# A change to a kernel

A Trainium2 kernel in Tile for eight cores. Each change is traced through the code before it is run; then its result is given, and at the end why.

## The inputs

From the reference program:

~~~python
D_MODEL = 1024
BATCH = 1
SEQ = 1024
DEPTH = 1
CONV_WIDTH = D_MODEL // 2
CONV_KERNEL = 31
N_HEADS = 8
HEAD_DIM = 64
ATT_WIDTH = N_HEADS * HEAD_DIM
N_BRANCH = 2
D_FF = -(-8 * D_MODEL // (3 * 256)) * 256
IN_COLS = 2 * CONV_WIDTH + 3 * ATT_WIDTH + N_BRANCH * D_MODEL
Q_BLOCK = 128
EPS = 1e-6
kernel_name = "hybrid_conformer_stickbreaking_block"
_drawn_inputs = setup_float32
def setup_float32(seed: int = 0) -> dict:
    key = jax.random.key(0)
    ks = jax.random.split(key, 20)
    D = D_MODEL
    return {
        "x": _normal(ks[0], (BATCH, SEQ, D), 1.0),
        "c": _normal(ks[1], (BATCH, D), 1.0),
        "ada_w": _normal(ks[2], (DEPTH, D, 6 * D), D ** -0.5),
        "ada_b": _normal(ks[3], (DEPTH, 6 * D), 0.02),
        "pre_mix_g": 1.0 + _normal(ks[4], (DEPTH, D), 0.02),
        "post_mix_g": 1.0 + _normal(ks[5], (DEPTH, D), 0.02),
        "pre_ffn_g": 1.0 + _normal(ks[6], (DEPTH, D), 0.02),
        "post_ffn_g": 1.0 + _normal(ks[7], (DEPTH, D), 0.02),
        "w_in": _normal(ks[8], (DEPTH, D, IN_COLS), D ** -0.5),
        "conv_w": _normal(ks[9], (DEPTH, CONV_KERNEL, CONV_WIDTH), CONV_KERNEL ** -0.5),
        "conv_b": _normal(ks[10], (DEPTH, CONV_WIDTH), 0.02),
        "conv_ln_g": 1.0 + _normal(ks[11], (DEPTH, CONV_WIDTH), 0.02),
        "conv_ln_b": _normal(ks[12], (DEPTH, CONV_WIDTH), 0.02),
        "w_conv_out": _normal(ks[13], (DEPTH, CONV_WIDTH, D), CONV_WIDTH ** -0.5),
        "w_att_out": _normal(ks[14], (DEPTH, ATT_WIDTH, D), ATT_WIDTH ** -0.5),
        "w_o": _normal(ks[15], (DEPTH, D, D), D ** -0.5),
        "w_ffn_in": _normal(ks[16], (DEPTH, D, 2 * D_FF), D ** -0.5),
        "w_ffn_out": _normal(ks[17], (DEPTH, D_FF, D), D_FF ** -0.5),
    }
def setup_float32(seed=0):
    import zlib
    import numpy as np
    out = dict(_drawn_inputs(seed))
    spreads = {}
    factors = {'pre_mix_g': 4.644,
     'post_mix_g': 4.761,
     'pre_ffn_g': 4.712,
     'post_ffn_g': 23.298,
     'conv_b': 6.61,
     'conv_ln_g': 25.892,
     'conv_ln_b': 26.178}
    for name, (base, spread) in spreads.items():
        noise = np.random.default_rng([zlib.crc32(name.encode()), seed]).standard_normal(out[name].shape)
        drawn = base * np.exp(spread * noise) if base else spread * noise
        out[name] = __import__('jax').numpy.asarray(drawn.astype(out[name].dtype))
    for name, factor in factors.items():
        out[name] = (out[name] * factor).astype(out[name].dtype)
    return out
def setup_inputs():
    return {k: jnp.asarray(v).astype(jnp.bfloat16) for k, v in setup_float32(0).items()}
~~~

## The kernel

This version passes the check below.

~~~python
from contextlib import ExitStack
from concourse import bass, mybir
from concourse.alu_op_type import AluOpType as ALU
from concourse.masks import make_identity
AF = mybir.ActivationFunctionType
BF = mybir.dt.bfloat16
F32 = mybir.dt.float32
I32 = mybir.dt.int32
GR = [list(range(8))]
EPS = 1e-6
NEG = -239616.0
ALLC = ("core_a", "core_b", "hbm")
def input_shard_spec():
    return {"ada_w": (None, ALLC, None), "c": (None, ALLC)}
def kernel(tc, ins, outs):
    nc = tc.nc
    es = ExitStack()
    pe, dve, act, pool_e, sp = nc.tensor, nc.vector, nc.scalar, nc.gpsimd, nc.sync
    SYNC = mybir.DependencyInfo(mybir.DependencyClass.Sync, mybir.DependencyReason.DATA)
    sb = es.enter_context(tc.sbuf_pool(name="sb", bufs=1))
    ps = es.enter_context(tc.psum_pool(name="ps", bufs=1))
    def T(name, shape, dt=BF, pool=None, **kw):
        return (pool or sb).tile(shape, dt, name=name, **kw)
    def P(shape, dt=F32, tag="mm", bufs=4, name=None):
        return ps.tile(shape, dt, name=name or tag, tag=tag, bufs=bufs)
    mod1 = T("mod1", [128, 8, 16], F32)
    mod2 = T("mod2", [128, 8, 32], F32)
    hA = [T(f"hA{h}", [128, 8, 8, 64]) for h in range(2)]
    h2A = [T(f"h2A{h}", [128, 8, 8, 64]) for h in range(2)]
    gR = [[T(f"gR{h}{i}", [128, 8, 64]) for i in range(2)] for h in range(2)]
    cR = [T(f"cR{h}", [128, 4, 64]) for h in range(2)]
    oR = [T(f"oR{h}", [128, 4, 64]) for h in range(2)]
    aR = [T(f"aR{h}", [128, 22, 64]) for h in range(2)]
    dsts = [mod1[:], mod2[:]] + [t[:] for t in hA + h2A + cR + oR + aR] + [t[:] for g in gR for t in g]
    NS = 24
    cc = es.enter_context(tc.collective(replica_groups=GR, shared_outs=dsts, sems=NS))
    nsem = [0]
    def bc(dst, src, **kw):
        i = nsem[0]
        nsem[0] += 1
        inc = cc.remote_dma_broadcast_einops(dst, src, remote_sem=cc.sems[i], **kw)
        cc.wait_inc(cc.sems[i], inc, acquire=[dst])
    early = tc.sbuf_pool(name="early", bufs=1)
    ep = early.__enter__()
    es.enter_context(tc.manual_schedule())
    pid = sp.partition_id()
    c1 = T("c1", [1, 128])
    act.dma_start(out=c1[:], in_=ins["c"][:, :])
    ada1 = T("ada1", [128, 2048], pool=ep)
    act.dma_start(out=ada1[:], in_=ins["ada_w"][0][:, 0:2048])
    prm = T("prm", [56, 128])
    act.dma_start(out=prm[0:48, :], in_=ins["ada_b"][0].rearrange("(k p) -> k p", p=128))
    act.dma_start(out=prm[48:56, :], in_=ins["pre_mix_g"][0].rearrange("(k p) -> k p", p=128))
    warm = T("warm", [128, 512])
    dve.memset(warm[:], 0.0)
    act.activation(warm[:, 0:1], warm[:, 0:1], AF.Sigmoid)
    xh = T("xh", [128, 2, 512])
    for d in range(2):
        sp.dma_start(out=xh[64 * d:64 * d + 64], in_=ins["x"][0].rearrange("(h t) c -> t h c", h=2)[bass.ds(pid * 64, 64), :, d * 512:(d + 1) * 512])
    W = ins["w_in"][0].rearrange("(k p) c -> p k c", p=128)
    wi = T("wi", [128, 8, 576], pool=ep)
    WSEG = ((1024, 64, 0), (1536, 64, 64), (2048, 64, 128), (0, 64, 192), (512, 64, 256), (2560, 128, 320), (3584, 128, 448))
    def load_w(i):
        base, n, o = WSEG[i]
        return sp.dma_start(out=wi[:, :, o:o + n], in_=W[:, :, bass.ds(pid * n + base, n)])
    def gate(dma, key):
        tc.add_manual_dep(dma.ins, marks[key].ins.name, SYNC, reason="pace")
    marks = {}
    ident = T("ident", [128, 128])
    make_identity(nc, ident[:])
    mask = T("mask", [128, 128])
    pool_e.memset(mask[:], NEG)
    pool_e.affine_select(out=mask[:], in_=mask[:], compare_op=ALU.is_ge, fill=0.0, base=0, pattern=[[1, 128]], channel_multiplier=-1)
    id2 = T("id2", [128, 64])
    dve.tensor_tensor(id2[:], ident[:, 0:64], ident[:, 64:128], ALU.add)
    pairM = T("pairM", [128, 2, 64], F32)
    dve.tensor_copy(pairM[:], id2[:].unsqueeze(1).to_broadcast([128, 2, 64]))
    ones = T("ones", [128, 128])
    dve.memset(ones[:], 1.0)
    onesd = T("onesd", [128, 128])
    dve.memset(onesd[:], 1.0 / 512)
    identf = T("identf", [64, 64], F32)
    pool_e.tensor_copy(identf[:], ident[0:64, 0:64])
    zer = T("zer", [128, 1024])
    pool_e.memset(zer[:], 0.0)
    U2 = T("U2", [128, 1056])
    pool_e.memset(U2[:], 0.0)
    Rb = [T(f"Rb{i}", [128, 1032]) for i in range(2)]
    for r in Rb:
        pool_e.memset(r[:], 1.0)
    def rsqrt_cols(ss, p, n, m=1):
        w = T("rw", [128, 2], F32, tag="rw", bufs=4)
        y = T("ry", [128, 2], F32, tag="ry", bufs=4)
        t = T("rt", [128, 2], F32, tag="rt", bufs=4)
        w, y, t = w[:p, 0:m], y[:p, 0:m], t[:p, 0:m]
        dve.tensor_scalar(w, ss, -0.5 / n, -0.5 * EPS, ALU.mult, ALU.add)
        dve.tensor_scalar(y.bitcast(I32), w.bitcast(I32), -0.5, 519526879.0, ALU.mult, ALU.add)
        for _ in range(2):
            if m == 1:
                dve.scalar_tensor_tensor(t, y, w, y, ALU.mult, ALU.mult)
            else:
                dve.tensor_tensor(t, y, y, ALU.mult)
                dve.tensor_tensor(t, t, w, ALU.mult)
            dve.scalar_tensor_tensor(y, t, 1.5, y, ALU.add, ALU.mult)
        return y
    junk = T("junk", [128, 512])
    def sq_sum(src, ss):
        act.activation(junk[:], src, AF.Square, accum_out=ss)
    def pair_rstd(ss, m=1):
        sm = P([128, 8], tag="sm", bufs=1)
        pe.matmul(sm[:, 0:m], lhsT=pairM[:].rearrange("p a b -> p (a b)"), rhs=ss, start=True, stop=True)
        return rsqrt_cols(sm[:, 0:m], 128, 1024, m)
    def to_T(xs):
        tr = P([128, 4, 2, 64], BF, tag="tr", bufs=1)
        for kk in range(4):
            pe.transpose(tr[:, kk].rearrange("p d t -> p (d t)"), xs[:, kk * 128:(kk + 1) * 128], ident[:])
        t = T("xT", [128, 4, 2, 64], tag="xT", bufs=2)
        act.activation(t[:], tr[:], AF.Copy)
        return t
    def affine_T(t, A, B, dst):
        for k in range(8):
            d, kk = k // 4, k % 4
            if k in (2, 4, 6):
                i = act.activation(dst[:, k, :], t[:, kk, d, :], AF.Identity, bias=B[:, k:k + 1], scale=A[:, k:k + 1])
            else:
                i = dve.tensor_scalar(dst[:, k, :], t[:, kk, d, :], A[:, k:k + 1], B[:, k:k + 1], ALU.mult, ALU.add)
        return i
    cps = P([128, 2], BF, tag="sm", bufs=1)
    pe.transpose(cps[:, 0:1], c1[:], ident[0:1, 0:1])
    csg = T("csg", [128, 1], F32)
    act.activation(csg[:], cps[:, 0:1], AF.Sigmoid)
    cT = T("cT", [128, 1])
    dve.tensor_tensor(cT[:], cps[:, 0:1], csg[:], ALU.mult)
    def modvec(ada, nch, dst, nm):
        mp = P([128, 32], tag="sm", bufs=1)
        for j in range(nch):
            pe.matmul(mp[:, j:j + 1], lhsT=ada[:, j * 128:(j + 1) * 128], rhs=cT[:], start=True, stop=True)
        m = T(nm, [128, nch], F32)
        marks[nm] = dve.tensor_copy(m[:], mp[:, 0:nch])
        bc(dst[:], m[:], repeat="R p f -> S p R f")
    def modsum(src, o, n):
        dve.tensor_reduce(md[:, o:o + n], src[:].rearrange("p r m -> p m r"), mybir.AxisListType.X, ALU.add)
        dve.tensor_tensor(md[:, o:o + n], md[:, o:o + n], pT[:, o:o + n], ALU.add)
    modvec(ada1, 16, mod1, "mo1")
    load_w(0)
    ssx = T("ssx", [128, 2], F32)
    sq_sum(xh[:, 0, :], ssx[:, 0:1])
    junk2 = T("junk2", [128, 512], pool=ep)
    dve.scalar_tensor_tensor(junk2[:], xh[:, 1, :], 1.0, xh[:, 1, :], ALU.mult, ALU.mult, accum_out=ssx[:, 1:2])
    rs = pair_rstd(ssx[:], 2)
    pps = P([128, 56], BF, tag="ys", bufs=1)
    pe.transpose(pps[:], prm[:], ident[0:56, 0:56])
    pT = T("pT", [128, 80], F32)
    trx = []
    for h in range(2):
        xs = T(f"xs1{h}", [128, 512], pool=ep)
        dve.tensor_scalar(xs[:], xh[:, h, :], rs[:, h:h + 1], 0.0, ALU.mult, ALU.add)
        trx.append(to_T(xs))
        if h == 0:
            act.activation(pT[:, 0:56], pps[:], AF.Copy)
    for i in (1, 2, 3, 4):
        gate(load_w(i), "mo1")
    pr2 = T("pr2", [40, 128])
    dve.memset(pr2[:], 0.0)
    for i, n in enumerate(["post_mix_g", "pre_ffn_g", "post_ffn_g"]):
        sp.dma_start(out=pr2[8 * i:8 * i + 8, :], in_=ins[n][0].rearrange("(k p) -> k p", p=128))
    for i, n in enumerate(["conv_ln_g", "conv_ln_b"]):
        sp.dma_start(out=pr2[24 + 4 * i:28 + 4 * i, :].rearrange("f (r p) -> f r p", r=8),
                     in_=ins[n][0].rearrange("(r f p) -> f r p", f=4, p=16))
    for i in range(2):
        sp.dma_start(out=pr2[32:33, 64 * i:64 * i + 64], in_=ins["conv_b"][0:1, bass.ds(pid * 64, 64)])
    cw = T("cw", [16, 2, 64])
    dve.memset(cw[:], 0.0)
    sp.dma_start(out=cw[0:15], in_=ins["conv_w"][0][0:30].rearrange("(i two) c -> i two c", two=2)[:, :, bass.ds(pid * 64, 64)])
    sp.dma_start(out=cw[15:16, 0, :], in_=ins["conv_w"][0][30:31, bass.ds(pid * 64, 64)])
    md = T("md", [128, 48], F32)
    modsum(mod1, 0, 16)
    A1 = T("A1", [128, 8], F32)
    dve.scalar_tensor_tensor(A1[:], md[:, 8:16], 1.0, pT[:, 48:56], ALU.add, ALU.mult)
    for h in range(2):
        ht = T(f"hT{h}", [128, 8, 64])
        marks["hT", h] = affine_T(trx[h], A1, md[:, 0:8], ht)
        bc(hA[h][:], ht[:], repeat="R p k t -> S p R k t")
    for i in (5, 6):
        gate(load_w(i), ("hT", 1))
    wps = P([128, 512], bufs=2)
    for i in range(9):
        w_ = pe.matmul(wps[:], lhsT=warm[:, 0:128], rhs=warm[:], start=True, stop=True)
        if i == 0:
            gate(w_, ("hT", 0))
    Dg = T("Dg", [128, 16, 64])
    cpar = T("cpar", [128, 16], F32)
    def conv_params():
        cwp = P([128, 64], BF, tag="sm", bufs=1)
        pe.transpose(cwp[:, 0:16], cw[:].rearrange("i a c -> i (a c)"), ident[0:16, 0:16])
        pe.transpose(cwp[:, 16:56], pr2[:], ident[0:40, 0:40])
        cwT = T("cwT", [128, 16])
        dve.tensor_copy(cwT[:], cwp[:, 0:16])
        dve.tensor_copy(pT[:, 56:80], cwp[:, 16:40])
        dve.tensor_copy(cpar[:, 0:9], cwp[:, 40:49])
        dve.tensor_tensor(Dg[:], id2[:].unsqueeze(1).to_broadcast([128, 16, 64]), cwT[:, 0:16].unsqueeze(2).to_broadcast([128, 16, 64]), ALU.mult)
    AD = ins["ada_w"][0]
    ada2 = T("ada2", [128, 4096], pool=ep)
    wco = T("wco", [128, 4, 1024])
    wao = T("wao", [128, 4, 1024])
    wo = T("wo", [128, 8, 1024])
    wf = T("wf", [128, 8, 704])
    wfoA = T("wfoA", [128, 9, 1024])
    wfo = [wfoA[:, F, :] for F in range(9)]
    FI = ins["w_ffn_in"][0].rearrange("(k p) c -> p k c", p=128)
    FO = ins["w_ffn_out"][0].rearrange("(r f p) c -> f r p c", f=22, p=16)
    WO = ins["w_o"][0].rearrange("(k p) c -> p k c", p=128)
    loads = []
    def ld(dst, src):
        loads.append(lambda: sp.dma_start(out=dst, in_=src))
    for i in range(4):
        ld(ada2[:, 1024 * i:1024 * i + 1024], AD[:, 2048 + 1024 * i:3072 + 1024 * i])
    for t, n in ((wco, "w_conv_out"), (wao, "w_att_out")):
        src = ins[n][0].rearrange("(r f p) c -> f r p c", f=4, p=16)
        for f in range(4):
            ld(t[:, f, :], src[f])
    for k in range(8):
        ld(wo[:, k, :], WO[:, k, :])
    for k in range(4):
        for i in range(2):
            ld(wf[:, 2 * k:2 * k + 2, 352 * i:352 * i + 352], FI[:, 2 * k:2 * k + 2, bass.ds(pid * 352 + 2816 * i, 352)])
    for F in range(9):
        ld(wfo[F], FO[F])
    def pace(inst, n=1):
        for _ in range(n):
            if loads:
                d = loads.pop(0)()
                tc.add_manual_dep(d.ins, inst.ins.name, SYNC, reason="pace")
    qT = T("qT", [64, 1024])
    kT = T("kT", [64, 1024])
    vt = T("vt", [128, 8, 64])
    def mm8(out, w, c0, c1, src, n=1):
        for k in range(8):
            i = pe.matmul(out, lhsT=w[:, k, c0:c1], rhs=src[:, :, k, :], start=k == 0, stop=k == 7)
            if k % 4 == 3:
                pace(i, n)
            if k == 3:
                yield
        return i
    def proj_qk(h, n=1):
        p = P([128, 512], bufs=2)
        yield from mm8(p[:], wi, 0, 128, hA[h], n)
        act.activation(qT[:, h * 512:(h + 1) * 512], p[0:64, :], AF.Copy)
        act.activation(kT[:, h * 512:(h + 1) * 512], p[64:128, :], AF.Copy)
        yield
    def proj_v(h, n=1):
        p = P([128, 4, 64], bufs=2)
        for b in range(4):
            for k in range(8):
                for g in range(2):
                    i = pe.matmul(p[64 * g:64 * g + 64, b, :], lhsT=hA[h][:, 2 * b + g, k, :], rhs=wi[:, k, 128:192], start=k == 0, stop=k == 7)
        pace(i, n)
        dve.tensor_copy(vt[:, 4 * h:4 * h + 4, :], p[:])
    def proj_u(h, n=1):
        p = P([128, 512], bufs=2)
        yield from mm8(p[:], wi, 192, 320, hA[h], n)
        sg = T("usg", [64, 512], tag="usg", bufs=1)
        act.activation(sg[:], p[64:128, :], AF.Sigmoid)
        o = 30 + h * 512
        dve.tensor_tensor(U2[0:64, o:o + 512], p[0:64, :], sg[:], ALU.mult)
        dve.tensor_copy(U2[64:128, o - 1:o + 511], U2[0:64, o:o + 512])
        yield
    def proj_g(h, i, n=1):
        p = P([128, 512], bufs=2)
        yield from mm8(p[:], wi, 320 + 128 * i, 448 + 128 * i, hA[h], n)
        gs = T(f"gS{h}{i}", [128, 512], pool=ep)
        act.activation(gs[:], p[:], AF.Sigmoid)
        bc(gR[h][i][:], gs[:], rearrange="R p (S t) -> S p R t", sizes=dict(t=64))
        yield
    def conv(h):
        p = P([128, 256], bufs=2)
        for i in range(16):
            for g in range(2):
                c0 = h * 512 + g * 256 + 2 * i
                m = pe.matmul(p[64 * g:64 * g + 64, :], lhsT=Dg[:, i, :], rhs=U2[:, c0:c0 + 256], start=i == 0, stop=i == 15)
        pace(m, 2)
        cs = T("cS", [64, 512], tag="cS", bufs=2)
        for g in range(2):
            act.activation(cs[:, g * 256:(g + 1) * 256], p[64 * g:64 * g + 64, :], AF.Identity, bias=cpar[64 * g:64 * g + 64, 8:9])
        bc(cR[h][:], cs[:], rearrange="R (f p) (S t) -> S (R p) f t", sizes=dict(p=16, t=64))
    nbt, bet, aTt, ot = {}, {}, {}, {}
    def att_z(b):
        L = (b + 1) * 128
        nb = T("nb", [128, 1024], F32, tag="nb", bufs=2)
        be = T("be", [128, 1024], tag="be", bufs=2)
        for s0 in range(0, L, 512):
            w = min(512, L - s0)
            z = P([128, 512], tag="z", bufs=2)
            last = s0 + w == L
            pe.matmul(z[:, 0:w], lhsT=qT[:, b * 128:(b + 1) * 128], rhs=kT[:, s0:s0 + w], start=True, stop=not last)
            if last:
                pe.matmul(z[:, w - 128:w], lhsT=ident[:], rhs=mask[:], start=False, stop=True)
            act.activation(nb[:, s0:s0 + w], z[:, 0:w], AF.Sigmoid, scale=-0.125)
            act.activation(be[:, s0:s0 + w], z[:, 0:w], AF.Sigmoid, scale=0.125)
        r = Rb[b % 2]
        dve.tensor_tensor_scan(r[:, 2:L + 1][:, ::-1], nb[:, 1:L][:, ::-1], zer[:, 1:L], 1.0, ALU.mult, ALU.add)
        dve.tensor_tensor(be[:, 0:L], be[:, 0:L], r[:, 2:L + 2], ALU.mult)
        bet[b] = be
    def att_tr(b):
        L = (b + 1) * 128
        tr = P([128, 1024], BF, tag="tr", bufs=1)
        for j in range(b + 1):
            pe.transpose(tr[:, j * 128:(j + 1) * 128], bet[b][:, j * 128:(j + 1) * 128], ident[:])
        aTt[b] = T("aT", [128, 1024], tag="aT", bufs=2)
        act.activation(aTt[b][:, 0:L], tr[:, 0:L], AF.Copy)
    def att_av(b):
        h = b // 4
        if b % 4 == 0:
            ot[h] = P([64, 512], tag="o", bufs=1)
        for j in range(b + 1):
            pe.matmul(ot[h][:, (b % 4) * 128:(b % 4 + 1) * 128], lhsT=vt[:, j, :], rhs=aTt[b][:, j * 128:(j + 1) * 128], start=j == 0, stop=j == b)
        if b % 4 == 3:
            os_ = T("oS", [64, 512], tag="oS", bufs=2)
            act.activation(os_[:], ot[h][:], AF.Copy)
            bc(oR[h][:], os_[:], rearrange="R (f p) (S t) -> S (R p) f t", sizes=dict(p=16, t=64))
    x2 = [T(f"x2{h}", [128, 512], F32) for h in range(2)]
    ggb = []
    def ln(h, res):
        u = cR[h]
        sm = P([128, 64], tag="sm", bufs=1)
        for f in range(4):
            pe.matmul(sm[:], lhsT=onesd[:], rhs=u[:, f, :], start=f == 0, stop=f == 3)
        xc = T("xc", [128, 4, 64], F32, tag="xc", bufs=2)
        dve.tensor_tensor(xc[:], u[:], sm[:].unsqueeze(1).to_broadcast([128, 4, 64]), ALU.subtract)
        sq = T("sq", [128, 4, 64], tag="sq", bufs=1)
        act.activation(sq[:], xc[:], AF.Square)
        yield
        sm = P([64, 1], tag="sm", bufs=1)
        for f in range(4):
            pe.matmul(sm[:], lhsT=sq[:, f, :], rhs=ones[:, 0:1], start=f == 0, stop=f == 3)
        rs = rsqrt_cols(sm[:], 64, 512)
        yield
        sm = P([128, 64], tag="sm", bufs=1)
        pe.matmul(sm[:], lhsT=rs.to_broadcast([64, 128]), rhs=identf[:], start=True, stop=True)
        dve.tensor_tensor(xc[:], xc[:], sm[:].unsqueeze(1).to_broadcast([128, 4, 64]), ALU.mult)
        yl = T("yl", [128, 4, 64], tag="yl", bufs=1)
        for f in range(4):
            dve.tensor_scalar(yl[:, f, :], xc[:, f, :], cpar[:, f:f + 1], cpar[:, 4 + f:5 + f], ALU.mult, ALU.add)
        sg = T("ysg", [128, 4, 64], tag="ysg", bufs=1)
        act.activation(sg[:], yl[:], AF.Sigmoid)
        uc = T("uc", [128, 4, 64], tag="uc", bufs=2)
        dve.tensor_tensor(uc[:], yl[:], sg[:], ALU.mult)
        res.append(uc)
        yield
    def branch(h, i, wt, r, res):
        p = P([128, 8, 64], tag="ys", bufs=1)
        for m in range(8):
            for f in range(4):
                j = pe.matmul(p[:, m, :], lhsT=wt[:, f, m * 128:(m + 1) * 128], rhs=r[:, f, :], start=f == 0, stop=f == 3)
            if m == 3:
                yield
        pace(j)
        m_ = T(f"mg{i}", [128, 8, 64], tag=f"mg{i}", bufs=2)
        dve.tensor_tensor(m_[:], p[:], gR[h][i][:], ALU.mult)
        res.append(m_)
        yield
    def ystage(h, mm):
        mg = T("mg", [128, 8, 64], tag="mg", bufs=1)
        dve.tensor_tensor(mg[:], mm[0][:], mm[1][:], ALU.add)
        yo = P([128, 512], tag="ys", bufs=1)
        for k in range(8):
            for d in range(2):
                j = pe.matmul(yo[64 * d:64 * d + 64, :], lhsT=mg[:, k, :], rhs=wo[:, k, d * 512:(d + 1) * 512], start=k == 0, stop=k == 7)
        pace(j)
        ss = T("ss", [128, 1], F32, tag="ss", bufs=4)
        sq_sum(yo[:], ss[:])
        yg = T("yg", [128, 512], F32, tag="yg", bufs=1)
        dve.tensor_tensor(yg[:], yo[:], ggb[0][:], ALU.mult)
        yield
        rs = pair_rstd(ss[:])
        dve.scalar_tensor_tensor(x2[h][:], yg[:], rs, xh[:, h, :], ALU.mult, ALU.add)
        ss = T("ss", [128, 1], F32, tag="ss", bufs=4)
        sq_sum(x2[h][:], ss[:])
        yield
        rs = pair_rstd(ss[:])
        xs = T("xs2", [128, 512], tag="xs2", bufs=1)
        dve.tensor_scalar(xs[:], x2[h][:], rs, 0.0, ALU.mult, ALU.add)
        yield
        tr = to_T(xs)
        ht = T(f"h2T{h}", [128, 8, 64])
        affine_T(tr, A2, md[:, 24:32], ht)
        bc(h2A[h][:], ht[:], repeat="R p k t -> S p R k t")
        yield
    def go(*gs):
        for g in gs:
            if callable(g):
                g()
            elif isinstance(g, tuple):
                g[0](*g[1:])
            else:
                next(g, None)
    qk0, u0, ga0, gb0 = proj_qk(0, 1), proj_u(0, 2), proj_g(0, 0, 2), proj_g(0, 1, 2)
    qk1, u1, ga1, gb1 = proj_qk(1, 1), proj_u(1), proj_g(1, 0), proj_g(1, 1)
    ucs, mgs = [[], []], [[], []]
    L0, L1 = ln(0, ucs[0]), ln(1, ucs[1])
    go(qk0, qk0, (proj_v, 0), (att_z, 0), (att_z, 1), (conv_params,), u0, u0, (att_z, 2), (att_tr, 0), (att_tr, 1))
    go(ga0, (att_z, 3), ga0, (att_av, 0), (att_av, 1), (conv, 0), (att_tr, 2), gb0, (att_tr, 3), gb0, (att_av, 2))
    modvec(ada2, 32, mod2, "mo2")
    go((att_av, 3))
    go(qk1, qk1, L0, (proj_v, 1), (att_z, 4), L0, u1, L0, u1)
    modsum(mod2, 16, 32)
    A2 = T("A2", [128, 8], F32)
    dve.scalar_tensor_tensor(A2[:], md[:, 32:40], 1.0, pT[:, 64:72], ALU.add, ALU.mult)
    for i, (m0, g0) in enumerate(((16, 56), (40, 72))):
        g = T(f"gg{i}", [128, 8])
        dve.tensor_tensor(g[:], md[:, m0:m0 + 8], pT[:, g0:g0 + 8], ALU.mult)
        p = P([128, 512], tag="sm", bufs=1)
        for d in range(2):
            for kk in range(4):
                pe.matmul(p[64 * d:64 * d + 64, kk * 128:(kk + 1) * 128], lhsT=g[:, 4 * d + kk:4 * d + kk + 1].to_broadcast([128, 64]), rhs=ident[:], start=True, stop=True)
        gb = T(f"ggb{i}", [128, 512])
        act.activation(gb[:], p[:], AF.Copy)
        ggb.append(gb)
    yc0 = branch(0, 0, wco, ucs[0][0], mgs[0])
    ya0 = branch(0, 1, wao, oR[0], mgs[0])
    go(yc0, (att_z, 5), yc0, (att_tr, 4), ya0, ya0, (att_av, 4))
    Y0 = ystage(0, mgs[0])
    go((conv, 1), (att_z, 6), Y0, (att_tr, 5), ga1, Y0, (att_av, 5), ga1, L1, Y0, (att_z, 7), (att_tr, 6), gb1, L1, Y0, (att_av, 6), gb1, L1)
    yc1 = branch(1, 0, wco, ucs[1][0], mgs[1])
    go(yc1, yc1, (att_tr, 7))
    early.__exit__(None, None, None)
    lp = es.enter_context(tc.sbuf_pool(name="late", bufs=1, reuse_waits="tile"))
    wfoB = T("wfoB", [128, 13, 1024], pool=lp)
    for F in range(9, 22):
        wfo.append(wfoB[:, F - 9, :])
        ld(wfo[F], FO[F])
    go((att_av, 7))
    def ffn_in(h):
        for m, M in enumerate((128, 128, 96)):
            pg = P([128, 512], bufs=2)
            yield from mm8(pg[0:M, :], wf, m * 128, m * 128 + M, h2A[h], 2)
            yield
            pu = P([128, 512], tag="z", bufs=2)
            yield from mm8(pu[0:M, :], wf, 352 + m * 128, 352 + m * 128 + M, h2A[h], 2)
            sg = T("fsg", [128, 512], tag="fsg", bufs=2)
            act.activation(sg[0:M], pg[0:M, :], AF.Sigmoid)
            dve.tensor_tensor(sg[0:M], pg[0:M, :], sg[0:M], ALU.mult)
            a = T(f"aS{m}", [128, 512], pool=lp, tag=f"aS{m}", bufs=1)
            dve.tensor_tensor(a[0:M], pu[0:M, :], sg[0:M], ALU.mult)
            nf = M // 16
            bc(aR[h][:, 8 * m:8 * m + nf, :], a[0:M], rearrange="R (f p) (S t) -> S (R p) f t", sizes=dict(p=16, t=64))
            yield
    def ffn_out(h):
        y = P([128, 512], tag="o", bufs=1)
        for F in range(22):
            for d in range(2):
                pe.matmul(y[64 * d:64 * d + 64, :], lhsT=aR[h][:, F, :], rhs=wfo[F][:, d * 512:(d + 1) * 512], start=F == 0, stop=F == 21)
            if F in (7, 15):
                yield
        ss = T("ss", [128, 1], F32, tag="ss", bufs=4)
        sq_sum(y[:], ss[:])
        yg = T("yg", [128, 512], F32, tag="yg", bufs=1)
        dve.tensor_tensor(yg[:], y[:], ggb[1][:], ALU.mult)
        yield
        rs = pair_rstd(ss[:])
        fs = T("fs", [128, 512], tag="fs", bufs=1)
        dve.scalar_tensor_tensor(fs[:], yg[:], rs, x2[h][:], ALU.mult, ALU.add)
        F_ = hA[h][:].rearrange("p r k t -> p r (k t)")
        bc(F_, fs[:], repeat="R p f -> S p R f")
        dst = outs[0][0].rearrange("(h r j) (d c) -> h d j r c", h=2, r=8, d=2)
        for d in range(2):
            sp.dma_start(out=dst[h, d], in_=F_[64 * d:64 * d + 64])
        yield
    ya1 = branch(1, 1, wao, oR[1], mgs[1])
    f0, f1 = ffn_in(0), ffn_in(1)
    go(f0, f0, ya1, ya1, f0, f0)
    Y1 = ystage(1, mgs[1])
    go(Y1, f0, f0, Y1, f0, f0, Y1, f0, f0, Y1, f0, f0)
    assert not loads, len(loads)
    o0, o1 = ffn_out(0), ffn_out(1)
    go(o0, o0, o0, f1, o0, *[f1] * 11, o1, o1, o1, o1)
    es.close()
~~~

## The check

Each version is built for the chip and then run in the instruction-level simulator with its race detector on. The run must end, and the outputs must be finite and agree with the reference within bounds. A version can fail by a data race, a semaphore race, a deadlock, NaN or inf, wrong values, a read of memory that it has not written, or a refusal by the build. The simulator fills memory that was never written with NaN and refuses most reads of bytes that still belong to an earlier tile. Tile gives a tile its slot at its first write; tiles of one tag take their slots in the order in which the code first writes them, while other ready work may be reordered; a deadlock over slots is found when the kernel is built. The race detector takes semaphore waits and drains, with what follows from them, as order. Queue order serves between TensorE's matmuls and transposes, except in the row-tile case below; on another engine it does not order a compute instruction's write after an earlier compute instruction's read, whatever the distance. It also counts as data races, when nothing orders them, two engines on one PSUM bank and 32-partition quadrant, reads included; two matmuls from different row tiles of one tiling mode into one bank and quadrant; and two Pool instructions in which different Q7 cores both read or both write the same 16 partitions, the cores being counted from each operand's start partition. A wait on an engine's compute instruction covers its earlier compute instructions. Most reads of SBUF or PSUM bytes last written under another tensor's name are refused, padding included.

## Change 1, to the kernel above

~~~diff
--- before.py
+++ after.py
@@ -32,7 +32,7 @@
     oR = [T(f"oR{h}", [128, 4, 64]) for h in range(2)]
     aR = [T(f"aR{h}", [128, 22, 64]) for h in range(2)]
     dsts = [mod1[:], mod2[:]] + [t[:] for t in hA + h2A + cR + oR + aR] + [t[:] for g in gR for t in g]
-    NS = 24
+    NS = 26
     cc = es.enter_context(tc.collective(replica_groups=GR, shared_outs=dsts, sems=NS))
     nsem = [0]
     def bc(dst, src, **kw):
@@ -42,21 +42,23 @@
         cc.wait_inc(cc.sems[i], inc, acquire=[dst])
     early = tc.sbuf_pool(name="early", bufs=1)
     ep = early.__enter__()
-    es.enter_context(tc.manual_schedule())
-    pid = sp.partition_id()
+    ET = mybir.EngineType
+    reg = ExitStack()
+    reg.enter_context(tc.manual_schedule())
     c1 = T("c1", [1, 128])
     act.dma_start(out=c1[:], in_=ins["c"][:, :])
     ada1 = T("ada1", [128, 2048], pool=ep)
     act.dma_start(out=ada1[:], in_=ins["ada_w"][0][:, 0:2048])
-    prm = T("prm", [56, 128])
-    act.dma_start(out=prm[0:48, :], in_=ins["ada_b"][0].rearrange("(k p) -> k p", p=128))
-    act.dma_start(out=prm[48:56, :], in_=ins["pre_mix_g"][0].rearrange("(k p) -> k p", p=128))
     warm = T("warm", [128, 512])
     dve.memset(warm[:], 0.0)
     act.activation(warm[:, 0:1], warm[:, 0:1], AF.Sigmoid)
+    pid = sp.partition_id()
     xh = T("xh", [128, 2, 512])
     for d in range(2):
         sp.dma_start(out=xh[64 * d:64 * d + 64], in_=ins["x"][0].rearrange("(h t) c -> t h c", h=2)[bass.ds(pid * 64, 64), :, d * 512:(d + 1) * 512])
+    prm = T("prm", [56, 128])
+    sp.dma_start(out=prm[0:48, :], in_=ins["ada_b"][0].rearrange("(k p) -> k p", p=128))
+    sp.dma_start(out=prm[48:56, :], in_=ins["pre_mix_g"][0].rearrange("(k p) -> k p", p=128))
     W = ins["w_in"][0].rearrange("(k p) c -> p k c", p=128)
     wi = T("wi", [128, 8, 576], pool=ep)
     WSEG = ((1024, 64, 0), (1536, 64, 64), (2048, 64, 128), (0, 64, 192), (512, 64, 256), (2560, 128, 320), (3584, 128, 448))
@@ -110,21 +112,26 @@
         sm = P([128, 8], tag="sm", bufs=1)
         pe.matmul(sm[:, 0:m], lhsT=pairM[:].rearrange("p a b -> p (a b)"), rhs=ss, start=True, stop=True)
         return rsqrt_cols(sm[:, 0:m], 128, 1024, m)
-    def to_T(xs):
-        tr = P([128, 4, 2, 64], BF, tag="tr", bufs=1)
+    def to_T(xs, tag="tr"):
+        tr = P([128, 4, 2, 64], BF, tag=tag, bufs=1)
         for kk in range(4):
             pe.transpose(tr[:, kk].rearrange("p d t -> p (d t)"), xs[:, kk * 128:(kk + 1) * 128], ident[:])
         t = T("xT", [128, 4, 2, 64], tag="xT", bufs=2)
         act.activation(t[:], tr[:], AF.Copy)
         return t
     def affine_T(t, A, B, dst):
-        for k in range(8):
-            d, kk = k // 4, k % 4
-            if k in (2, 4, 6):
-                i = act.activation(dst[:, k, :], t[:, kk, d, :], AF.Identity, bias=B[:, k:k + 1], scale=A[:, k:k + 1])
-            else:
-                i = dve.tensor_scalar(dst[:, k, :], t[:, kk, d, :], A[:, k:k + 1], B[:, k:k + 1], ALU.mult, ALU.add)
-        return i
+        for d in range(2):
+            for kk in range(4):
+                k = 4 * d + kk
+                if kk == 3 or k == 6:
+                    act.activation(dst[:, k, :], t[:, kk, d, :], AF.Identity, bias=B[:, k:k + 1], scale=A[:, k:k + 1])
+                else:
+                    i = dve.tensor_scalar(dst[:, k, :], t[:, kk, d, :], A[:, k:k + 1], B[:, k:k + 1], ALU.mult, ALU.add)
+            yield i
+    def gather_h(dst, src, halves):
+        for i in range(halves):
+            n = 8 // halves
+            bc(dst[:, :, n * i:n * i + n, :], src[:, n * i:n * i + n, :], repeat="R p k t -> S p R k t")
     cps = P([128, 2], BF, tag="sm", bufs=1)
     pe.transpose(cps[:, 0:1], c1[:], ident[0:1, 0:1])
     csg = T("csg", [128, 1], F32)
@@ -155,7 +162,7 @@
     for h in range(2):
         xs = T(f"xs1{h}", [128, 512], pool=ep)
         dve.tensor_scalar(xs[:], xh[:, h, :], rs[:, h:h + 1], 0.0, ALU.mult, ALU.add)
-        trx.append(to_T(xs))
+        trx.append(to_T(xs, ("tr", "o")[h]))
         if h == 0:
             act.activation(pT[:, 0:56], pps[:], AF.Copy)
     for i in (1, 2, 3, 4):
@@ -179,15 +186,19 @@
     dve.scalar_tensor_tensor(A1[:], md[:, 8:16], 1.0, pT[:, 48:56], ALU.add, ALU.mult)
     for h in range(2):
         ht = T(f"hT{h}", [128, 8, 64])
-        marks["hT", h] = affine_T(trx[h], A1, md[:, 0:8], ht)
-        bc(hA[h][:], ht[:], repeat="R p k t -> S p R k t")
+        for d, i in enumerate(affine_T(trx[h], A1, md[:, 0:8], ht)):
+            marks["hT", h] = i
+            if h == 0:
+                bc(hA[0][:, :, 4 * d:4 * d + 4, :], ht[:, 4 * d:4 * d + 4, :], repeat="R p k t -> S p R k t")
+        if h == 1:
+            bc(hA[1][:], ht[:], repeat="R p k t -> S p R k t")
     for i in (5, 6):
         gate(load_w(i), ("hT", 1))
     wps = P([128, 512], bufs=2)
-    for i in range(9):
-        w_ = pe.matmul(wps[:], lhsT=warm[:, 0:128], rhs=warm[:], start=True, stop=True)
-        if i == 0:
-            gate(w_, ("hT", 0))
+    for i in range(7):
+        pe.matmul(wps[:], lhsT=warm[:, 0:128], rhs=warm[:], start=True, stop=True)
+    reg.close()
+    reg.enter_context(tc.manual_schedule(engines={ET.SP, ET.Pool, ET.PE}))
     Dg = T("Dg", [128, 16, 64])
     cpar = T("cpar", [128, 16], F32)
     def conv_params():
@@ -226,8 +237,11 @@
             ld(wf[:, 2 * k:2 * k + 2, 352 * i:352 * i + 352], FI[:, 2 * k:2 * k + 2, bass.ds(pid * 352 + 2816 * i, 352)])
     for F in range(9):
         ld(wfo[F], FO[F])
+    credit = [0.0]
     def pace(inst, n=1):
-        for _ in range(n):
+        credit[0] += 1.3 * n
+        while credit[0] >= 1:
+            credit[0] -= 1
             if loads:
                 d = loads.pop(0)()
                 tc.add_manual_dep(d.ins, inst.ins.name, SYNC, reason="pace")
@@ -357,7 +371,7 @@
         pace(j)
         m_ = T(f"mg{i}", [128, 8, 64], tag=f"mg{i}", bufs=2)
         dve.tensor_tensor(m_[:], p[:], gR[h][i][:], ALU.mult)
-        res.append(m_)
+        res[i] = m_
         yield
     def ystage(h, mm):
         mg = T("mg", [128, 8, 64], tag="mg", bufs=1)
@@ -383,8 +397,8 @@
         yield
         tr = to_T(xs)
         ht = T(f"h2T{h}", [128, 8, 64])
-        affine_T(tr, A2, md[:, 24:32], ht)
-        bc(h2A[h][:], ht[:], repeat="R p k t -> S p R k t")
+        for d, _ in enumerate(affine_T(tr, A2, md[:, 24:32], ht)):
+            bc(h2A[h][:, :, 4 * d:4 * d + 4, :], ht[:, 4 * d:4 * d + 4, :], repeat="R p k t -> S p R k t")
         yield
     def go(*gs):
         for g in gs:
@@ -394,49 +408,46 @@
                 g[0](*g[1:])
             else:
                 next(g, None)
-    qk0, u0, ga0, gb0 = proj_qk(0, 1), proj_u(0, 2), proj_g(0, 0, 2), proj_g(0, 1, 2)
-    qk1, u1, ga1, gb1 = proj_qk(1, 1), proj_u(1), proj_g(1, 0), proj_g(1, 1)
-    ucs, mgs = [[], []], [[], []]
+    qk0, u0, ga0, gb0 = proj_qk(0), proj_u(0), proj_g(0, 0), proj_g(0, 1)
+    qk1, u1, ga1, gb1 = proj_qk(1), proj_u(1), proj_g(1, 0), proj_g(1, 1)
+    ucs, mgs = [[], []], [{}, {}]
     L0, L1 = ln(0, ucs[0]), ln(1, ucs[1])
-    go(qk0, qk0, (proj_v, 0), (att_z, 0), (att_z, 1), (conv_params,), u0, u0, (att_z, 2), (att_tr, 0), (att_tr, 1))
-    go(ga0, (att_z, 3), ga0, (att_av, 0), (att_av, 1), (conv, 0), (att_tr, 2), gb0, (att_tr, 3), gb0, (att_av, 2))
+    A2 = T("A2", [128, 8], F32)
+    def mod_late():
+        modsum(mod2, 16, 32)
+        dve.scalar_tensor_tensor(A2[:], md[:, 32:40], 1.0, pT[:, 64:72], ALU.add, ALU.mult)
+        for i, (m0, g0) in enumerate(((16, 56), (40, 72))):
+            g = T(f"gg{i}", [128, 8])
+            dve.tensor_tensor(g[:], md[:, m0:m0 + 8], pT[:, g0:g0 + 8], ALU.mult)
+            p = P([128, 512], tag="sm", bufs=1)
+            for d in range(2):
+                for kk in range(4):
+                    pe.matmul(p[64 * d:64 * d + 64, kk * 128:(kk + 1) * 128], lhsT=g[:, 4 * d + kk:4 * d + kk + 1].to_broadcast([128, 64]), rhs=ident[:], start=True, stop=True)
+            gb = T(f"ggb{i}", [128, 512])
+            act.activation(gb[:], p[:], AF.Copy)
+            ggb.append(gb)
+    go(qk0, qk0, (proj_v, 0), (att_z, 0), (att_z, 1), (conv_params,), u0, u0, (att_z, 2), (att_tr, 0))
+    go(ga0, (att_z, 3), (att_tr, 1), (att_av, 0), ga0, (att_tr, 2), (att_av, 1), (conv, 0), (att_av, 2), (att_tr, 3), gb0, (att_av, 3), gb0)
     modvec(ada2, 32, mod2, "mo2")
-    go((att_av, 3))
-    go(qk1, qk1, L0, (proj_v, 1), (att_z, 4), L0, u1, L0, u1)
-    modsum(mod2, 16, 32)
-    A2 = T("A2", [128, 8], F32)
-    dve.scalar_tensor_tensor(A2[:], md[:, 32:40], 1.0, pT[:, 64:72], ALU.add, ALU.mult)
-    for i, (m0, g0) in enumerate(((16, 56), (40, 72))):
-        g = T(f"gg{i}", [128, 8])
-        dve.tensor_tensor(g[:], md[:, m0:m0 + 8], pT[:, g0:g0 + 8], ALU.mult)
-        p = P([128, 512], tag="sm", bufs=1)
-        for d in range(2):
-            for kk in range(4):
-                pe.matmul(p[64 * d:64 * d + 64, kk * 128:(kk + 1) * 128], lhsT=g[:, 4 * d + kk:4 * d + kk + 1].to_broadcast([128, 64]), rhs=ident[:], start=True, stop=True)
-        gb = T(f"ggb{i}", [128, 512])
-        act.activation(gb[:], p[:], AF.Copy)
-        ggb.append(gb)
+    ya0 = branch(0, 1, wao, oR[0], mgs[0])
+    go(qk1, L0, qk1, L0, ya0, ya0, L0, (proj_v, 1), (att_z, 4), u1, (att_z, 5))
     yc0 = branch(0, 0, wco, ucs[0][0], mgs[0])
-    ya0 = branch(0, 1, wao, oR[0], mgs[0])
-    go(yc0, (att_z, 5), yc0, (att_tr, 4), ya0, ya0, (att_av, 4))
+    go(yc0, yc0, u1, (mod_late,), (att_tr, 4))
     Y0 = ystage(0, mgs[0])
-    go((conv, 1), (att_z, 6), Y0, (att_tr, 5), ga1, Y0, (att_av, 5), ga1, L1, Y0, (att_z, 7), (att_tr, 6), gb1, L1, Y0, (att_av, 6), gb1, L1)
-    yc1 = branch(1, 0, wco, ucs[1][0], mgs[1])
-    go(yc1, yc1, (att_tr, 7))
+    go(Y0, (att_z, 6), ga1, (att_av, 4), Y0, (att_tr, 5), ga1, (att_z, 7), Y0, (conv, 1), (att_av, 5), Y0, gb1, (att_tr, 6), L1, gb1, (att_av, 6), L1, (att_tr, 7))
     early.__exit__(None, None, None)
     lp = es.enter_context(tc.sbuf_pool(name="late", bufs=1, reuse_waits="tile"))
     wfoB = T("wfoB", [128, 13, 1024], pool=lp)
     for F in range(9, 22):
         wfo.append(wfoB[:, F - 9, :])
         ld(wfo[F], FO[F])
-    go((att_av, 7))
     def ffn_in(h):
         for m, M in enumerate((128, 128, 96)):
             pg = P([128, 512], bufs=2)
-            yield from mm8(pg[0:M, :], wf, m * 128, m * 128 + M, h2A[h], 2)
+            yield from mm8(pg[0:M, :], wf, m * 128, m * 128 + M, h2A[h])
             yield
             pu = P([128, 512], tag="z", bufs=2)
-            yield from mm8(pu[0:M, :], wf, 352 + m * 128, 352 + m * 128 + M, h2A[h], 2)
+            yield from mm8(pu[0:M, :], wf, 352 + m * 128, 352 + m * 128 + M, h2A[h])
             sg = T("fsg", [128, 512], tag="fsg", bufs=2)
             act.activation(sg[0:M], pg[0:M, :], AF.Sigmoid)
             dve.tensor_tensor(sg[0:M], pg[0:M, :], sg[0:M], ALU.mult)
@@ -468,10 +479,13 @@
         yield
     ya1 = branch(1, 1, wao, oR[1], mgs[1])
     f0, f1 = ffn_in(0), ffn_in(1)
-    go(f0, f0, ya1, ya1, f0, f0)
+    go(f0, (att_av, 7), f0, L1, f0)
+    yc1 = branch(1, 0, wco, ucs[1][0], mgs[1])
+    go(ya1, ya1, f0, yc1, yc1, f0)
     Y1 = ystage(1, mgs[1])
-    go(Y1, f0, f0, Y1, f0, f0, Y1, f0, f0, Y1, f0, f0)
+    go(Y1, f0, f0, Y1, f0, f0, Y1, f0, Y1, f0, f0)
     assert not loads, len(loads)
     o0, o1 = ffn_out(0), ffn_out(1)
     go(o0, o0, o0, f1, o0, *[f1] * 11, o1, o1, o1, o1)
+    reg.close()
     es.close()
~~~

### Trace

1. Hunks in order.
- `NS = 24` becomes 26: collective semaphores.
- The manual schedule moves to its own `reg` stack. `prm` loads go from the ACT queue to SP, and `pid` is read later.
- `to_T` takes a PSUM tag. `affine_T` becomes a generator over `d`. `gather_h` is added.
- The second `to_T` of the input uses tag `o`.
- `hA[0]` is broadcast in two halves of k. The warm matmuls drop to 7 and lose their gate. `reg` closes and reopens with `engines={ET.SP, ET.Pool, ET.PE}`.
- `pace` gets a credit of 1.3 per unit.
- `branch` stores into a dict, `res[i] = m_`.
- `h2A` is broadcast in halves.
- The main `go` sequence is reordered, the mod2 work becomes `mod_late`, and the pacing arguments `n` drop to 1.
- The tail of the sequence is reordered, with `(att_av, 7)`, one `L1` and `yc1` later, and `reg.close()` comes before `es.close()`.

2. Semaphores: does `nsem` stay below 26? Calls of `bc`: modvec 2; hA 2+1 = 3; gR 4; cR 2; oR 2; h2A 2·2 = 4; aR 3·2 = 6; final fs 2. The sum is 25, indices 0 to 24. Each index is used once, so no wait can be met by another broadcast's increments. `gather_h` is never called and uses none.

3. `prm` on SP. `xh`'s loads and `prm` follow `pid = sp.partition_id()`; `load_w` uses `pid` later still. The rows 0:48 and 48:56 are written before `pe.transpose(pps[:], prm[:], ...)`. The two loads need no `pid`. Closed.

4. `affine_T`. For d=0, k=0,1,2 run on DVE and k=3 on ACT; for d=1, k=4,5 on DVE and k=6,7 on ACT. All eight k are written. At the first yield k 0 to 3 are traced, and `bc(hA[0][:, :, 4 * d:4 * d + 4, :], ht[:, 4 * d:4 * d + 4, :]` reads exactly those; at d=1 it reads 4 to 7. `i` at the second yield is k=5 on DVE, and `marks["hT", 1]` uses it only to pace `load_w`. The h=1 whole broadcast comes after the inner loop. Destination and source shapes are [128,8,4,64] and [128,4,64], matching `R p k t -> S p R k t`. `hA` is fully covered before `mm8` reads `src[:, :, k, :]`, since both halves are acquired earlier in the code.

5. PSUM. Tags: mm 2, tr 1, z 2, o 1, ys 1, sm 1, which is 8 banks. The `o` tile of `to_T` holds 4·2·64·2 = 1024 bytes per partition, within the 2 KiB bank. Its one reader is the ACT copy into `xT`; the next `o` tile is `ot[0]`, far later. The copies go to `xT` with two slots for two tiles. No growth.

6. Lazy loads are the delicate part: a load exists only after `pace` pops it. The order is ada2 (1–4), wco (5–8), wao (9–12), wo (13–20), wf (21–28), wfoA (29–37), wfoB (38–50). Units by hand:
- qk0 2, v0 1, u0 2, ga0 2, conv0 2, gb0 2: 11 units, 14.3 credit, 14 loads. `modvec(ada2...)` needs 4.
- qk1 2: 13 units, 16 loads. `ya0` needs wao, load 12. Good.
- ya0, v1 and u1's first half: 16 units, 20 loads. yc0 needs load 8; its pace gives 17 units, 22 loads; u1's end gives 18, 23 loads.
- Y0's first step reads all of wo, load 20. Good. Its pace makes 19 units.
- ga1 2, conv1 2, gb1 2: 25 units, 32.5, 32 loads. All of wf (28) is issued before f0, and the list is not yet empty when the 13 wfoB entries are appended.
- f0 12, ya1 1, yc1 1, Y1 1: 40 units, 52 credit against 50 loads. Load 50 goes at unit 39 (50.7), so rounding in the additions does not matter. `assert not loads` holds, and wfoB is issued before `ffn_out`.

7. Generator counts. Does any body remain unfinished? qk, u, g: 2 nexts each. `ln`: three for L0; L1 gets two in the Y0 line and a third in `go(f0, (att_av, 7), f0, L1, f0)`, after which `ucs[1][0]` is read. `branch`: 2 each. `ystage`: Y0 four, Y1 four. `ffn_in`: 4 per m, 12 in all; f0 gets 3 + 2 + 7 = 12; f1 gets 1 + 11. `ffn_out`: four each. All complete.

8. Producers before readers. `ya0` reads `oR[0]`, broadcast in `att_av(3)`, which now precedes it, and `gR[0][1]`, finished by the second gb0. `mod_late` appends `ggb[0]` and writes `A2` before Y0 starts; `pT[:, 56:80]` comes from `conv_params`. Y0's fourth step fills `h2A[0]` before f0. `ya1` follows `att_av(7)`, which fills `oR[1]`. L1 follows `(conv, 1)`, which follows both u1 steps. `mgs` dicts hold keys 0 and 1 before `mm[0]`, `mm[1]` are read. Closed.

9. Slots and deadlock. `att_z(2)` precedes `att_tr(0)`, and now `att_z(3)` precedes `att_tr(1)`, with `be` at two slots. Does be(3) lock up? Its ACT write waits for be(1)'s release by `att_tr(1)` on PE. PE issues z(3) first, which needs only a z slot (z(1), consumed long before), then `att_tr(1)`, which needs `tr` released by the aT(0) copy. That copy precedes be(3) in the code and needs only a free `aT` slot. No cycle.
Later: z(4) needs tr(2), z(5) needs tr(3), z(6) needs tr(4), z(7) needs tr(5); all are earlier.
aT: tr(2) writes after av(0), tr(3) after av(1), tr(4) after av(2), tr(5) after av(3), tr(6) after av(4), tr(7) after av(5), all earlier.
mm: never more than one generator tile is open while conv or another projection takes the second. ys: each pair of `branch` steps is contiguous, and `yo` is consumed within Y's first step. `sm` is consumed within the step that writes it.

10. ACT and DVE leave the manual schedule in the second region. Can reordering break data? Dependencies are tracked per tile and semaphores are emitted; tag order stays code order. `Rb`, `junk`, `md` and `U2` are named tiles with tracked accesses. `yo` is read by ACT (`sq_sum`) and DVE (`yg`): the Trainium skill on PSUM makes two readers in one bank and quadrant a collision, but the bank tracker serialises two engines within one tensor. Slot waits follow step 9, so reordering of ready work adds no cycle.

11. Remote write into `hA` at the end: could another core's `fs` land while `hA` is still read here? A core sends `fs` for h=0 after receiving `aR[0]` from all cores, whose sources come from ffn matmuls that follow gb1 in PE order. The Trainium skill on TensorE says matmuls start and complete in program order, so all readers of `hA` are past. For h=1 the same chain through `aR[1]` holds.

12. Early pool. At `early.__exit__`, `wi`'s last reader (gb1) and `ada2`'s (modvec) are traced; the `gS` broadcasts too. wfoB loads wait per tile. `reg.close()` then `es.close()` closes the contexts inside out enough: pools stay open until after the region.

13. Weighing: semaphore count, load pacing, generator counts, slots and cross-core reuse all close. The riskiest new access is `ya0`'s early read of `wao` and Y0's read of `wo` under the new pacing; `credit[0] += 1.3 * n` gives 16 and 20 or more loads by then, against 12 and 20 needed. The remaining doubt is the mixed scheduling of ACT and DVE beside in-order PE and Pool. The forecast is a pass.

Verdict before the run: it passes the check (chance of passing: 82 in 100).

### Result

The version passed the check.

## Why change 1 passed

A near version read memory that it had not written, or went out of bounds:

~~~text
concourse.bass_interp.WorkerFailure: Worker process crashed during simulation: 1 (exit code 1), 2 (exit code 1), 3 (exit code 1), 4 (exit code 1), 5 (exit code 1), 6 (exit code 1), 7 (exit code 1), 8 (exit code 1)
Worker 1 raised RuntimeError: Attempt to read data for sbuf tensor wo_298 (id: 64) accessed memory that's uninitialized
(The other workers' errors are in this exception's `raised`, and on stderr.)
~~~

From that version to this one:

~~~diff
--- before.py
+++ after.py
@@ -238,6 +238,9 @@
     for F in range(9):
         ld(wfo[F], FO[F])
+    credit = [0.0]
     def pace(inst, n=1):
-        for _ in range(n):
+        credit[0] += 1.3 * n
+        while credit[0] >= 1:
+            credit[0] -= 1
             if loads:
                 d = loads.pop(0)()
@@ -442,8 +445,8 @@
         for m, M in enumerate((128, 128, 96)):
             pg = P([128, 512], bufs=2)
-            yield from mm8(pg[0:M, :], wf, m * 128, m * 128 + M, h2A[h], 2)
+            yield from mm8(pg[0:M, :], wf, m * 128, m * 128 + M, h2A[h])
             yield
             pu = P([128, 512], tag="z", bufs=2)
-            yield from mm8(pu[0:M, :], wf, 352 + m * 128, 352 + m * 128 + M, h2A[h], 2)
+            yield from mm8(pu[0:M, :], wf, 352 + m * 128, 352 + m * 128 + M, h2A[h])
             sg = T("fsg", [128, 512], tag="fsg", bufs=2)
             act.activation(sg[0:M], pg[0:M, :], AF.Sigmoid)
~~~

The place where this could most easily have broken is `ystage`, which reads every `wo[:, k, ...]` in Y0's first step. A load exists only once `pace` pops it from `loads`, and `wo` is loads 13 to 20 (4 `ada2`, 4 `wco`, 4 `wao` before it). Units of `pace` before Y0: qk0 2, v0 1, u0 2, ga0 2, conv0 2, gb0 2, qk1 2, ya0 1, v1 1, yc0 1, u1 2, which is 18.

With `credit[0] += 1.3 * n` that is 23.4, so 23 loads are issued and all of `wo` is written. In the near version `for _ in range(n)` issues 18, leaving `wo[:, 6]` and `wo[:, 7]` with no load traced before the matmuls. The message names `wo_298` as uninitialized, which fits; it does not print which k. The near version's `n` of 2 in `ffn_in` comes too late to help Y0.

The kernel before the change passed `n=2` to u0, ga0 and gb0 and ran `(conv, 1)` before Y0: 26 loads there. The rule comes from the code and the message: a load not yet popped is no dependency, and the read finds unwritten bytes.

On a chip. No chip run of this version is shown, and a pass in the simulator leaves that open.

The trace in hindsight. The forecast was right. Step 6 decided it: it ran the load queue by hand, reaching 18 units and 23 loads at Y0 against the 20 needed, the very count the near version misses. It also got 50 loads in all, with 40 units and 52 credit before `assert not loads`, and these recount correctly. The 25 broadcasts of step 2 and the `be` and `aT` slot order of step 9 recount as well. Step 10's reordering argument and step 12's "inside out enough" rested on builder behaviour that is not printed; the pass settles both for the check.

To carry over. When a change cuts pacing arguments or moves a consumer earlier in a kernel that issues loads lazily from a queue, count the loads popped before each consumer's first read against that load's position in the queue.
